# A change to a kernel

A Trainium2 kernel in Tile. Each change is traced through the code before it is run; then its result is given, and at the end why.

## The inputs

From the reference program:

~~~python
D_MODEL = 1024
BATCH = 1
SEQ = 512
DEPTH = 1
MLA_HEADS = 8
MLA_Q_LORA = 256
MLA_KV_LORA = 128
MLA_NOPE = 64
MLA_ROPE = 32
MLA_V = 64
MLA_QK = MLA_NOPE + MLA_ROPE
MLA_WIDTH = MLA_HEADS * MLA_V
ROPE_THETA = 10000.0
FOX_HEADS = 8
FOX_HEAD_DIM = 64
FOX_WIDTH = FOX_HEADS * FOX_HEAD_DIM
Q_BLOCK = 128
IN_SPLIT_SIZES = (MLA_Q_LORA, MLA_KV_LORA, MLA_ROPE, FOX_WIDTH, FOX_WIDTH, FOX_WIDTH, FOX_HEADS, D_MODEL, D_MODEL)
IN_COLS = MLA_Q_LORA + MLA_KV_LORA + MLA_ROPE + 3 * FOX_WIDTH + FOX_HEADS + 2 * D_MODEL
N_EXPERTS = 64
N_GROUPS = 8
TOPK_GROUPS = 4
TOP_K = 6
D_EXPERT = 256
D_SHARED = 256
ROUTED_SCALE = 2.5
EXPERT_BLOCK = 128
N_MOD = 6
NORM_EPS = 1e-6
NEG_INF = -1e30
kernel_name = 'adaln_mla_fox_gated_hybrid_moe'
_drawn_inputs = setup_inputs
def setup_inputs(seed: int = 0) -> dict:
    key = jax.random.key(seed)
    ks = jax.random.split(key, 25)
    L, D, E = DEPTH, D_MODEL, N_EXPERTS
    def gain(k, shape):
        return 1.0 + 0.02 * jax.random.normal(k, shape, jnp.float32)
    offset = jax.random.randint(ks[2], (BATCH, 1), 0, 1024, dtype=jnp.int32)
    return {
        'x': jax.random.normal(ks[0], (BATCH, SEQ, D), jnp.float32),
        'c': jax.random.normal(ks[1], (BATCH, D), jnp.float32),
        'positions': jnp.arange(SEQ, dtype=jnp.int32)[None, :] + offset,
        'w_mod': dense_init(ks[3], (L, D, N_MOD * D), D, 0.5),
        'b_mod': 0.02 * jax.random.normal(ks[4], (L, N_MOD * D), jnp.float32),
        'g_mix_norm': gain(ks[5], (L, D)),
        'w_in': dense_init(ks[6], (L, D, IN_COLS), D),
        'b_forget': 1.0 + 3.0 * jax.random.uniform(ks[7], (L, FOX_HEADS), jnp.float32),
        'g_q_lat': gain(ks[8], (L, MLA_Q_LORA)),
        'w_q_up': dense_init(ks[9], (L, MLA_Q_LORA, MLA_HEADS * MLA_QK), MLA_Q_LORA),
        'g_kv_lat': gain(ks[10], (L, MLA_KV_LORA)),
        'w_kv_up': dense_init(ks[11], (L, MLA_KV_LORA, MLA_HEADS * (MLA_NOPE + MLA_V)), MLA_KV_LORA),
        'w_o_mla': dense_init(ks[12], (L, MLA_WIDTH, D), MLA_WIDTH),
        'w_o_fox': dense_init(ks[13], (L, FOX_WIDTH, D), FOX_WIDTH),
        'w_out': dense_init(ks[14], (L, D, D), D),
        'g_ffn_norm': gain(ks[15], (L, D)),
        'w_router': dense_init(ks[16], (L, D, E), D),
        'b_router': 0.01 * jax.random.normal(ks[17], (L, E), jnp.float32),
        'w_exp_gate': dense_init(ks[18], (L, E, D, D_EXPERT), D),
        'w_exp_up': dense_init(ks[19], (L, E, D, D_EXPERT), D),
        'w_exp_down': dense_init(ks[20], (L, E, D_EXPERT, D), D_EXPERT),
        'w_sh_gate': dense_init(ks[21], (L, D, D_SHARED), D),
        'w_sh_up': dense_init(ks[22], (L, D, D_SHARED), D),
        'w_sh_down': dense_init(ks[23], (L, D_SHARED, D), D_SHARED),
        'g_final': gain(ks[24], (D,)),
    }
def setup_inputs(seed=0):
    import zlib
    import numpy as np
    out = dict(_drawn_inputs(seed))
    spreads = {}
    factors = {'g_mix_norm': 3.602,
     'g_q_lat': 8.0,
     'g_kv_lat': 7.517,
     'g_final': 8.437,
     'g_ffn_norm': 2.889}
    for name, (base, spread) in spreads.items():
        noise = np.random.default_rng([zlib.crc32(name.encode()), seed]).standard_normal(out[name].shape)
        drawn = base * np.exp(spread * noise) if base else spread * noise
        out[name] = __import__('jax').numpy.asarray(drawn.astype(out[name].dtype))
    for name, factor in factors.items():
        out[name] = (out[name] * factor).astype(out[name].dtype)
    return out
~~~

## The kernel

This version passes the check below. Parts that the changes do not touch are left out, as marked.

~~~python
import math
from contextlib import ExitStack
import numpy as np
import concourse.bass as bass
import concourse.tile as tile
from concourse import mybir
from concourse.bass import ds
F32 = mybir.dt.float32
F32R = mybir.dt.float32r
BF = mybir.dt.bfloat16
I32 = mybir.dt.int32
I16 = mybir.dt.int16
U32 = mybir.dt.uint32
AF = mybir.ActivationFunctionType
ALU = mybir.AluOpType
AX = mybir.AxisListType
PSUM = bass.MemoryType.PSUM
DRAM = bass.MemoryType.DRAM
D = 1024
S = 512
NT = S // 128
KD = D // 128
EPS = 1e-6
NEG = -1e30
MAGIC = 12582912.0
MAN, WB, LASTM = ["DVE", "Pool", "Activation"], 1, 1
WARM = 11, 26, 10
FILL = (3, 3, 4, 2, 2, 1)
SEEDED, LAG = 2, 2
GUB, KS, DLAG = 2, 4, 2
TG, NB, WIDE, NORD = 2, 1, 256, (0, 1)
SE = 2, 1, 1
PUSH, PUSH2 = (0, 1, 4), (0, 0, 2, 1)
EARLY = 1
SPL = (4, 7)
HOLD = 0
HREST = (1, 2, 3)
FOL = 1
SEQ = (((2, 3), ()), ((3, 3), ["n0"]), ((2, 2), ()), ((3, 2), ["s0", "n1", "r0"]), ((2, 1), ()), ((3, 1), ["s1", "p0", "r1"]),
# ... lines 40 to 47 stand in the diff
UNITS = [3] * E0 + [4] + [3] * 10 + [2] * 41 + [1] * 8
def make_layout():
    small = [r for r in range(E0, 64) if UNITS[r] == 1]
    big = [r for r in range(E0, 64) if UNITS[r] > 2]
    mid = [r for r in range(E0, 64) if UNITS[r] == 2]
    head = [r for e in range(E0) for r in (e, small.pop(0))]
    spread = []
    for group in (big, mid):
        spread += [((i + 0.5) / len(group), r) for i, r in enumerate(group)]
    ranks = head + [r for _, r in sorted(spread)] + small
    layout, at = [], 0
    for r in ranks:
        pieces, left = [], UNITS[r]
        while left:
            n = min(left, 4 - at % 4)
            pieces.append((at // 4, at % 4, n, UNITS[r] - left))
            at, left = at + n, left - n
        layout.append((r, pieces))
    assert at % 4 == 0
    return layout, at // 4
LAYOUT, TILES = make_layout()
def two_pi_parts():
    rest, parts = 2.0 * math.pi, []
    for _ in range(3):
        e = math.floor(math.log2(rest)) - 7
        q = math.floor(rest / 2.0 ** e) * 2.0 ** e
        parts.append(q)
        rest -= q
    return parts + [rest]
def build(ctx, tc, a, out, dbg=None):
    nc = tc.nc
    V, A, G, PE, SP = nc.vector, nc.scalar, nc.gpsimd, nc.tensor, nc.sync
# ... lines 80 to 89 left out
    ident = const.tile([128, 128], F32, name="ident")
    G.memset(ident, 1.0)
    G.affine_select(ident, ident, [[1, 128]], ALU.is_equal, 0.0, base=0, channel_multiplier=-1)
    ones = const.tile([128, 128], F32, name="ones")
    G.memset(ones, 1.0)
# ... lines 95 to 101 left out
    V.tensor_copy(identb, ident)
# ... lines 103 to 106 left out
    p1 = ExitStack()
    hpool = pool("hpool", stack=p1, side="right")
# ... lines 109 to 111 left out
    wpool = pool("wpool", 2, stack=p1, side="right")
# ... lines 113 to 118 left out
    def warm(n):
        for _ in range(n):
            PE.matmul(idle[:, 0:128], ident, ident, start=True, stop=True)
    warm(WARM[0])
    def mm3(o, l, r, start, stop):
        PE.matmul(o, l[0], r[0], start=start, stop=False)
        PE.matmul(o, l[1], r[0], start=False, stop=False)
        return PE.matmul(o, l[0], r[1], start=False, stop=stop)
# ... lines 127 to 137 left out
    def up_weights():
# ... lines 139 to 142 left out
        for k in range(2):
            nH = lambda t: t[:, k, 0:4].rearrange("p a (b c) -> p (a b) c", c=64)
            rH = lambda t: t[:, k, 4:6].rearrange("p a (b c) -> p (a b) c", c=32)
            s0 = lambda t: t[:, k, 6:8].rearrange("p a (b c) -> p (a b) c", c=32)[:, :, 0:16]
            s1 = lambda t: t[:, k, 6:8].rearrange("p a (b c) -> p (a b) c", c=32)[:, :, 16:32]
            for sel, src in ((nH, wq[:, k, :, 0:64]), (rH, wq[:, k, :, 64:96]),
                             (s0, wq[:, k, :, 80:96]), (s1, wq[:, k, :, 64:80])):
# ... lines 150 to 158 left out
    def rope_tables():
# ... lines 160 to 173 left out
        A.activation(sinT, ang, AF.Sin, scale=ropec[:, 1:2])
        A.activation(cosT, ang, AF.Sin, scale=0.5)
# ... lines 176 to 179 left out
    with ExitStack() as st:
# ... lines 181 to 205 left out
        A.activation(ce, crow, AF.Exp, scale=-1.0)
# ... lines 207 to 209 left out
        V.tensor_copy(cs, ce[:, :, None].to_broadcast([128, 8, 32]))
        sel4 = px.tile([128, 1], F32, name="sel4")
        V.tensor_reduce(sel4, ident[:, 0:128:32], AX.X, ALU.add)
        vps = tr_p.tile([128, S], F32, name="vps", tag="tr")
        PE.transpose(vps[:, 0:24], vec, ident[0:24, 0:24])
# ... lines 215 to 230 left out
        def shift_k(k):
            mk = mks.pop(k)
# ... lines 233 to 238 left out
        def hidden_k(k):
            if k:
                shift_k(k)
            tp = tr_p.tile([128, S], F32, name="tp", tag="tr")
            for i in range(NT):
                PE.transpose(tp[:, i * 128:(i + 1) * 128], x[:, i, k * 128:(k + 1) * 128], ident)
# ... lines 245 to 247 left out
            V.tensor_scalar(h, tp, ab[:, k, 1:2], ab[:, k, 0:1], op0=ALU.mult, op1=ALU.add)
# ... lines 249 to 279 left out
        for k in range(KD):
            if k + 1 < KD:
                if k + 2 < KD:
                    wm.append(load_k(k + 2))
# ... lines 284 to 299 left out
    def w_chunk(c0, n=256):
        w = wpool.tile([128, KD, n], F32, name="w", tag="raw")
        SP.dma_start(w, wiv[:, :, c0:c0 + n])
# ... lines 303 to 313 left out
    def mod_steps():
        def close(q, ms):
# ... lines 316 to 326 left out
            for g in range(2):
                PE.matmul(mp[g * 32:(g + 1) * 32], ones[:, 0:32], ms[:, g * 512:(g + 1) * 512], start=True, stop=True)
# ... lines 329 to 334 left out
        for q in range(2, 6):
            ms = modp.tile([128, D], F32, name="ms")
            for k in range(8):
# ... lines 338 to 345 left out
                else:
                    to = w if k else ms
                    if MODE[q - 2][k] == "a":
                        A.mul(to, w, by)
                    else:
                        G.tensor_tensor(to, w, by.to_broadcast([128, D]), ALU.mult)
# ... lines 352 to 361 left out
    def gate_steps(tag):
        for j in range(2):
            for b in range(2 - 2 * j, KD):
# ... lines 365 to 372 left out
                A.activation(gates[j][b], o, AF.Tanh, scale=0.5)
# ... lines 374 to 376 left out
    def fill(n):
        for _ in range(n):
# ... lines 379 to 391 left out
    for b in range(2):
        A.activation(gates[0][b], heads[4 + b], AF.Tanh, scale=0.5)
# ... lines 394 to 396 left out
    for m, (src, n) in enumerate(((sq[0], 256), (sq[2], 128))):
        for i in range(NT):
            PE.matmul(ssum[:, m * NT + i:m * NT + i + 1], src[:, i * 128:(i + 1) * 128], ones[:, 0:1],
# ... lines 400 to 405 left out
    for m, (srcs, gain) in enumerate((([q0, q1], gq), ([kv0], gkv))):
        rs = tr_p.tile([128, S], F32, name="rs", tag="tr")
        for i in range(NT):
            PE.matmul(rs[:, i * 128:(i + 1) * 128],
                      var[:, 1, m * NT + i:m * NT + i + 1].to_broadcast([128, 128]), ident, start=True, stop=True)
        rsb = lat.tile([128, S], F32, name=f"rs{m}")
        A.copy(rsb, rs)
        for j, src in enumerate(srcs):
# ... lines 414 to 418 left out
            normed.append((H, L))
# ... lines 420 to 426 left out
    SP.dma_start(kT[64:96], kp1[:, None, :].to_broadcast([32, 8, S]))
# ... lines 428 to 469 left out
    A.activation(fe[fr], fe[fr], AF.Exp, scale=-1.0)
    A.activation(fe[fr], fe[fr], AF.Ln, bias=1.0)
# ... lines 472 to 483 left out
    for j in range(2, 4):
        SP.dma_start(f(cumd[:, j]), ones[0:8, None, :].to_broadcast([8, 4, 128]))
# ... lines 486 to 492 left out
    def attention(logits, v, oH, oL, att):
        for b in range(4):
            PT = {}
            for h in (2 * b, 2 * b + 1):
                P = []
                for i in range(NT):
# ... lines 499 to 509 left out
                    P.append(p)
                for j in range(NT):
                    tp = tr_p.tile([128, S], F32, name="tp", tag="tr")
                    for i in range(j, NT):
                        PE.transpose(tp[:, (i - j) * 128:(i - j + 1) * 128], P[i][:, j * 128:(j + 1) * 128], ident)
                    m = (NT - j) * 128
                    pt = att.tile([128, m], F32, name="pt", tag=f"pt{j}", bufs=2)
                    if j % 2:
                        V.tensor_copy(pt[:, :m], tp[:, :m])
                    else:
                        A.copy(pt[:, :m], tp[:, :m])
# ... lines 521 to 531 left out
    modp = pool("modp", 1, stack=p1, side="right")
    steps = mod_steps()
    dump("omH", f(omH))
    for n, _ in enumerate(gate_iter):
        if n % GST == GST - 1:
            next(steps, None)
    def mod_fill():
        for _ in range(MODS):
# ... lines 540 to 548 left out
    for b in range(4):
# ... lines 550 to 555 left out
        for e in range(2):
            r, q, h = slice(e * 64, e * 64 + 64), slice(64 - e * 64, 128 - e * 64), 2 * b + e
            A.mul(qHL[r, h], o[r], 0.125)
# ... lines 559 to 566 left out
    for b in range(4):
# ... lines 568 to 573 left out
        tp = tr_p.tile([128, S], F32, name="tp", tag="tr")
        for i in range(NT):
            PE.transpose(tp[:, i * 128:(i + 1) * 128], vT[:, i * 128:(i + 1) * 128], ident)
        V.tensor_copy(vf[:, :, b * 128:(b + 1) * 128], tp.rearrange("p (i f) -> p i f", f=128))
    for _ in steps:
        pass
    dump("vf", vf)
    p1.close()
    wegv, weuv, wedv = a["w_exp_gate"][0], a["w_exp_up"][0], a["w_exp_down"][0]
    late = []
    def push():
        if late:
            late.pop(0)()
# ... lines 587 to 597 left out
    def load_expert(slot, e, parts=1, now=True):
# ... lines 599 to 606 left out
        for k in range(0, KD, KD // parts):
            for j, src in enumerate((wegv, weuv)):
                v = src[e].rearrange("o (p k) f -> (o p) k f", k=KD)
                moves.append((gu[:, j, k:k + KD // parts], v[:, k:k + KD // parts]))
        moves.append((dn, wedv[e].rearrange("o (p j) n -> (o p) j n", j=2)))
        for to, src in moves:
            if now:
                SP.dma_start(to, src)
            else:
                late.append(lambda to=to, src=src: SP.dma_start(to, src))
        return gu, dn
    WT, fixed = {}, [q for q, (rank, _) in enumerate(LAYOUT) if rank < E0]
# ... lines 619 to 646 left out
    def branch(wo, j, b, oH, oL):
        if (j, b) not in raw:
            branch_raw(wo, j, b)
        wH, wL = parts.pop((j, b), None) or branch_split(wo, j, b)
# ... lines 651 to 665 left out
    slots.append([pool("wpd", 1, side="right")] * 2)
# ... lines 667 to 684 left out
    slots.append([wpc, wpb])
# ... lines 686 to 690 left out
    for b in range(KD):
        if b in PUSH:
            push()
        if b in SPL:
            chunks.append(out_split(len(chunks)))
# ... lines 696 to 704 left out
    NE, STRIDE, FAR = 64, 640, 1 << 20
# ... lines 706 to 709 left out
    hs = keep.tile([128, 2, S], F32, name="hs")
# ... lines 711 to 721 left out
    G.iota(iota_e, pattern=[[1, NE]], base=0, channel_multiplier=0, allow_small_or_imprecise_dtypes=True)
# ... lines 723 to 727 left out
    before = rt.tile([128, 128], BF, name="before")
    G.affine_select(before, onesb, [[1, 128]], ALU.is_gt, 0.0, base=0, channel_multiplier=-1)
    ecol = rt.tile([128, 1], F32, name="ecol")
    G.iota(ecol, pattern=[[0, 1]], base=0, channel_multiplier=1, allow_small_or_imprecise_dtypes=True)
    tokid = rt.tile([128, NT], I32, name="tokid")
    G.iota(tokid, pattern=[[128, NT]], base=0, channel_multiplier=1)
    pays = [rt.tile([128, 6, 2], I32, name=f"pay{i}") for i in range(NT)]
    for i in range(NT):
        G.tensor_copy(pays[i][:, :, 0], tokid[:, i:i + 1].to_broadcast([128, 6]))
    pairs = rt.tile([128, NE], F32, name="pairs")
    G.tensor_tensor(pairs, ident[:, 0:NE], ident[:, NE:2 * NE], ALU.add)
    sel = rt.tile([128, NT, NE], BF, name="sel")
    table = dram.tile([NE * STRIDE, 2], I32, name="table")
    empty = rt.tile([128, 64, 2], I32, name="empty", tag="lgT")
    G.memset(empty[:, :, 0], FAR)
    G.memset(empty[:, :, 1], 0)
    scat = []
    np2 = pool("np2", 1, stack=nst)
    SP.dma_start(gmb, bc(modd[2 * D:3 * D]))
    for _ in range(PUSH2[0]):
        push()
    for i in range(2):
        SP.dma_start(acc[:, i], xr[:, i])
    for c in (2, 3):
        for _ in range(PUSH2[c - 1]):
            push()
        if c > 2:
            out_raw(c)
        chunks.append(out_split(c))
    for _ in range(PUSH2[3]):
        push()
    while late:
        push()
    SP.dma_start(ab2[:, 0], modd[4 * D:5 * D].rearrange("(p k) -> p k", k=KD))
    SP.dma_start(ab2[:, 1], modd[3 * D:4 * D].rearrange("(p k) -> p k", k=KD))
    for i in range(2, NT):
        SP.dma_start(acc[:, i], xr[:, i])
    for q in range(5):
# ... lines 766 to 772 stand in the diff
    def out_proj(i, c, W):
        t = slice(i % 2 * 128, i % 2 * 128 + 128)
        mH, mL = mg[i // 2]
        n = slice(c * 256, c * 256 + 256)
        o = mm_p.tile([128, S], F32, name="o", tag="mm")
        for k in range(KD):
            last[0] = mm3(o[:, :256], (mH[:, k, t], mL[:, k, t]), (W[0][:, k], W[1][:, k]), k == 0, k == KD - 1)
        tt = np2.tile([128, 256], F32, name="tt")
        V.tensor_tensor(tt, o[:, :256], gmb[:, n], ALU.mult)
        (G if i < 2 else V).tensor_tensor(acc[:, i, n], acc[:, i, n], tt, ALU.add)
    def modulate(eng, out, src, k):
        if eng is A:
            A.activation(out, src, AF.Identity, bias=ab2[:, 1, k:k + 1], scale=ab2[:, 0, k:k + 1])
        else:
            V.tensor_scalar(out, src, ab2[:, 0, k:k + 1], ab2[:, 1, k:k + 1], op0=ALU.mult, op1=ALU.add)
    def norm2(i):
        t = slice(i * 128, (i + 1) * 128)
        h2p = np2.tile([128, KD, 128], F32, name="h2p", bufs=2)
        A.activation(h2p.rearrange("p k f -> p (k f)"), acc[:, i], AF.Square, accum_out=st2[:, 0, i:i + 1])
        V.tensor_scalar(st2[:, 0, i:i + 1], st2[:, 0, i:i + 1], 1.0 / D, EPS, op0=ALU.mult, op1=ALU.add)
        pows[i] = G.tensor_tensor(st2[:, 1, i:i + 1], st2[:, 0, i:i + 1], mh[:, 0:1], ALU.pow)
        V.tensor_scalar(h2p.rearrange("p k f -> p f k"), acc[:, i].rearrange("p (f k) -> p f k", k=KD),
                        st2[:, 1, i:i + 1], None, op0=ALU.mult)
        SP.dma_start(h2d[t], h2p.rearrange("p k f -> p (k f)"))
        for g in range(2):
            tp = tr_p.tile([128, S], F32, name="tp", tag="tr")
            for k in range(4):
                PE.transpose(tp[:, k * 128:(k + 1) * 128], h2p[:, g * 4 + k], ident)
            for k in range(4):
                modulate(V if i > 2 and k % 2 else A, h2T[:, g * 4 + k, t], tp[:, k * 128:(k + 1) * 128], g * 4 + k)
    r_ = lambda shape, dt, name: rt.tile(shape, dt, name=name)
    scores, picks, places, pows, chosen = {}, {}, {}, {}, []
    def score(i):
# ... lines 806 to 814 left out
        sc = rt.tile([128, NE], F32, name="sc", bufs=2)
        A.activation(sc, lg[:, :NE], AF.Exp, scale=-1.0)
        scores[i] = sc
    def route(i):
        sc = scores.pop(i)
        V.tensor_scalar(sc, sc, 1.0, None, op0=ALU.add)
        V.reciprocal(sc, sc)
        ch = r_([128, 8, 8], F32, "ch")
        V.tensor_tensor(ch, sc.rearrange("p (g e) -> p g e", e=8), brow.rearrange("p (g e) -> p g e", e=8), ALU.add)
        g8 = r_([128, 8, 8], F32, "g8")
        for g in range(8):
            V.max(g8[:, g], ch[:, g])
        gs = r_([128, 8], F32, "gs")
        V.tensor_tensor(gs, g8[:, :, 0], g8[:, :, 1], ALU.add)
        ga, gb = gs[:, :, None].to_broadcast([128, 8, 8]), gs[:, None, :].to_broadcast([128, 8, 8])
        ahead = r_([128, 8, 8], F32, "ahead")
        even = r_([128, 8, 8], F32, "even")
        V.tensor_tensor(ahead, gb, ga, ALU.is_gt)
        V.tensor_tensor(even, gb, ga, ALU.is_ge)
        V.copy_predicated(ahead, low8, even)
        gr = r_([128, 8], F32, "gr")
        V.tensor_reduce(gr, ahead, AX.X, ALU.add)
        kept = r_([128, 8], I32, "kept")
        V.tensor_scalar(kept, gr, float(4) - 0.5, None, op0=ALU.is_lt)
        chm = rt.tile([128, 8, 8], F32, name="chm")
        (V if CHM else G).memset(chm, NEG)
        V.copy_predicated(chm, kept[:, :, None].to_broadcast([128, 8, 8]), ch)
        m8 = r_([128, 8], F32, "m8")
        ix = r_([128, 8], U32, "ix")
        chf = chm.rearrange("p g e -> p (g e)")
        V.max(m8, chf)
        V.max_index(ix, m8, chf)
        ixf = rt.tile([128, 8], F32, name=f"ixf{i}")
        V.tensor_copy(ixf, ix)
        oh = rt.tile([128, 6, NE], BF, name="oh", bufs=2)
        V.tensor_tensor(oh, iota_e[:, None, :].to_broadcast([128, 6, NE]),
                        ixf[:, 0:6, None].to_broadcast([128, 6, NE]), ALU.is_equal)
        with nc.allow_low_precision(reason="zeros and ones"):
            V.tensor_reduce(sel[:, i], oh.rearrange("p j e -> p e j"), AX.X, ALU.add)
        ohs = r_([128, 6, NE], F32, "ohs")
        V.tensor_tensor(ohs, oh, sc[:, None, :].to_broadcast([128, 6, NE]), ALU.mult)
        g6 = r_([128, 2, 6], F32, "g6")
        V.tensor_reduce(g6[:, 0], ohs, AX.X, ALU.add)
        gsum = r_([128, 2], F32, "gsum")
        V.tensor_reduce(gsum[:, 0:1], g6[:, 0], AX.X, ALU.add)
        V.reciprocal(gsum[:, 1:2], gsum[:, 0:1])
        pay = pays[i]
        V.tensor_scalar(f(pay[:, :, 1]), g6[:, 0], gsum[:, 1:2], 2.5, op0=ALU.mult, op1=ALU.mult)
        picks[i] = oh, ixf, pay
    def place(i):
        oh, ixf, pay = picks.pop(i)
        pos = mm_p.tile([128, S], F32, name="pos", tag="mm")
        for q in range(i):
            m = PE.matmul(pos[:, :NE], onesb, sel[:, q], start=(q == 0), stop=False)
            if q == 0 and FOL:
                follow(m, last[0])
        m = PE.matmul(pos[:, :NE], before, sel[:, i], start=(i == 0), stop=True)
        if FOL:
            follow(m, last[0])
        ohs = r_([128, 6, NE], F32, "ohs")
        at = rt.tile([128, 6], F32, name=f"at{i}")
        V.tensor_tensor(ohs, oh, pos[:, None, :NE].to_broadcast([128, 6, NE]), ALU.mult)
        V.tensor_reduce(at, ohs, AX.X, ALU.add)
        adr = rt.tile([128, 6], I32, name=f"adr{i}")
        V.scalar_tensor_tensor(adr, ixf[:, 0:6], float(STRIDE), at, op0=ALU.mult, op1=ALU.add)
        places[i] = adr, pay
        chosen.append((ixf, at, pay))
    def scatter(i):
        adr, pay = places.pop(i)
        for j in range(6):
            d = G.indirect_dma_start(out=table, out_offset=bass.IndirectOffsetOnAxis(ap=adr[:, j:j + 1], axis=0),
                                     in_=pay[:, j], in_offset=None)
            if i in PW:
                follow(d, pows[PW[i]])
            for e in scat:
                tc.declare_no_dep(d.ins, e.ins, reason="every entry has its own row")
            scat.append(d)
    wsg, wsd = shared
    def shared_in(g, blocks=range(2)):
        t = slice(g * 256, g * 256 + 256)
        for b in blocks:
            og = s_p.tile([128, S], F32, name="og", tag="s")
            ou = s_p.tile([128, S], F32, name="ou", tag="s")
            for j, o in ((0, og), (1, ou)):
                for k in range(KD):
                    m = PE.matmul(o[:, :256], wsg[:, j, k, b * 128:(b + 1) * 128], h2T[:, k, t],
# ... lines 901 to 916 stand in the diff
        for i in range(2):
            out_proj(i, c, chunks[c])
    for c in (1, 0):
        out_raw(c)
        chunks[c] = out_split(c)
    WT[fixed[2]] = load_expert(3, slice(2, 3))
    for (i, c), todo in SEQ:
        out_proj(i, c, chunks[c])
        for fn, j in todo:
            {"n": norm2, "s": score, "c": scatter, "r": route, "p": place, "h": lambda j: shared_in(j // 2, [j % 2])}[fn](j)
    SP.dma_start(gfb, bc(modd[5 * D:6 * D]))
    WT[fixed[3]] = load_expert(4, slice(3, 4))
    krow = rt.tile([128, NE], F32, name="krow")
    V.tensor_scalar(krow, iota_e, -1.0, float(NE - 1), op0=ALU.mult, op1=ALU.add)
    V.tensor_scalar(krow[:, 0:E0], krow[:, 0:E0], 1e6, None, op0=ALU.add)
    kcol = rt.tile([128, 1], F32, name="kcol")
    G.tensor_scalar(kcol, ecol, -1.0, float(NE - 1), op0=ALU.mult, op1=ALU.add)
    G.tensor_scalar(kcol[0:E0], kcol[0:E0], 1e6, None, op0=ALU.add)
    cr = mm_p.tile([128, S], F32, name="cr", tag="mm")
    cc = mm_p.tile([128, S], F32, name="cc", tag="mm")
    for i in range(NT):
        PE.matmul(cr[:, :NE], onesb, sel[:, i], start=(i == 0), stop=(i == NT - 1))
    for i in range(NT):
        PE.matmul(cc[0:NE, 0:1], sel[:, i], onesb[:, 0:1], start=(i == 0), stop=(i == NT - 1))
    cnt = rt.tile([NE, 4], F32, name="cnt")
    rowk = rt.tile([128, NE], F32, name="rowk")
    V.scalar_tensor_tensor(rowk, cr[:, :NE], float(NE), krow, op0=ALU.mult, op1=ALU.add)
    V.tensor_copy(cnt[:, 0:1], cc[0:NE, 0:1])
    V.scalar_tensor_tensor(cnt[:, 1:2], cnt[:, 0:1], float(NE), kcol[0:NE], op0=ALU.mult, op1=ALU.add)
    cmpk = rt.tile([NE, NE], F32, name="cmpk")
    V.scalar_tensor_tensor(cmpk, rowk[0:NE], cnt[:, 1:2], ones[0:NE, 0:NE], op0=ALU.is_gt, op1=ALU.mult,
                           accum_out=cnt[:, 2:3])
    ohr = rt.tile([NE, NE], F32, name="ohr")
    V.tensor_scalar(ohr, iota_e[0:NE], cnt[:, 2:3], None, op0=ALU.is_equal)
    pm = mm_p.tile([128, S], F32, name="pm", tag="mm")
    PE.matmul(pm[0:1, :NE], ecol[0:NE], ohr, start=True, stop=True)
    sched = keep.tile([1, 2, NE], I32, name="sched")
    V.tensor_copy(sched[:, 0], pm[0:1, :NE])
    V.tensor_scalar(sched[:, 1], pm[0:1, :NE], float(STRIDE), None, op0=ALU.mult)
    first_pieces = [(rank, u, n, r) for rank, pieces in LAYOUT for T, u, n, r in pieces if T == 0]
    holds = np2.tile([128, 8, 128], F32, name="h2p", bufs=2)
    steps = holds[:, NT]
    small = holds[:, NT + 1]
    V.tensor_scalar(steps[:, 0:NE], iota_e, 1.0, None, op0=ALU.add)
    V.tensor_scalar(steps[:, NE:128], iota_e, 1.0 + NE, None, op0=ALU.add)
    tokv = small[:, 0:NT]
    V.tensor_copy(tokv, tokid)
    V.tensor_scalar(tokv, tokv, -float(FAR), None, op0=ALU.add)
    who, gcol = [], []
    for j, (rank, u, n, r) in enumerate(first_pieces):
        if rank < E0:
            who.append(float(rank))
        else:
            ep = mm_p.tile([128, S], F32, name="ep", tag="mm")
            PE.matmul(ep[:, 0:1], ecol[0:NE].to_broadcast([NE, 128]), ohr[:, rank:rank + 1], start=True, stop=True)
            who.append(small[:, 8 + j:9 + j])
            V.tensor_copy(who[-1], ep[:, 0:1])
        for i, (ixf, at, pay) in enumerate(chosen):
            pc = small[:, 16 + j * NT + i:17 + j * NT + i]
            p1 = small[:, 64 + i * 6:70 + i * 6]
            if j == 0:
                V.tensor_scalar(p1, at, 1.0, None, op0=ALU.add)
            V.scalar_tensor_tensor(small[:, 96:102], ixf[:, 0:6], who[j], p1, op0=ALU.is_equal, op1=ALU.mult,
                                   accum_out=pc)
# ... lines 981 to 988 stand in the diff
        for j, (rank, u, n, r) in enumerate(first_pieces):
            for i, (ixf, at, pay) in enumerate(chosen):
                gc = small[:, 32 + j * NT + i:33 + j * NT + i]
                V.scalar_tensor_tensor(small[:, 104:110], ixf[:, 0:6], who[j], f(pay[:, :, 1]), op0=ALU.is_equal,
                                       op1=ALU.mult, accum_out=gc)
                for v in range(u, u + n):
                    PE.matmul(gt[v * 32:v * 32 + 32, 0:1], holds[:, i, v * 32:v * 32 + 32], gc, start=(i == 0),
                              stop=(i == NT - 1))
        V.tensor_copy(f(tb[:, 0, 1:2]), gt[:, 0:1])
    ovr = rt.tile([NE, 8], F32, name="ovr")
    ov2 = rt.tile([NE, 2, NE], F32, name="ov2")
    G.memset(ovr[:, 0:1], 32.0 * UNITS[-1])
    for r in range(1, NE):
        step = 32.0 * (UNITS[r - 1] - UNITS[r])
        if step:
            V.tensor_scalar(ovr[:, 7:8], cnt[:, 2:3], r - 0.5, step, op0=ALU.is_lt, op1=ALU.mult)
            V.tensor_tensor(ovr[:, 0:1], ovr[:, 0:1], ovr[:, 7:8], ALU.add)
    V.tensor_tensor(ovr[:, 1:2], cnt[:, 0:1], ovr[:, 0:1], ALU.subtract)
    V.tensor_scalar(ov2[:, 0, 0:4], iota_e[0:NE, 0:4], 128.0, None, op0=ALU.mult)
    V.scalar_tensor_tensor(ov2[:, 1, 0:4], ov2[:, 0, 0:4], ovr[:, 1:2], ones[0:NE, 0:4], op0=ALU.is_lt,
                           op1=ALU.mult, accum_out=ovr[:, 2:3])
    nbb = rt.tile([NE, 1], BF, name="nbb")
    V.tensor_copy(nbb, ovr[:, 2:3])
    ob = mm_p.tile([128, S], F32, name="ob", tag="mm")
    PE.matmul(ob[0:NE, 0:1], before[0:NE, 0:NE], nbb, start=True, stop=True)
    V.tensor_copy(ovr[:, 3:4], ob[0:NE, 0:1])
    V.tensor_tensor(ovr[:, 4:5], ovr[:, 3:4], ovr[:, 2:3], ALU.add)
# ... lines 1016 to 1020 left out
    V.tensor_tensor(ov2[:, 1], ov2[:, 1], ov2[:, 0], ALU.mult)
    om = mm_p.tile([128, S], F32, name="om", tag="mm")
    PE.matmul(om[0:1, 0:NE], ecol[0:NE], ov2[:, 0], start=True, stop=True)
    om2 = mm_p.tile([128, S], F32, name="om2", tag="mm")
    PE.matmul(om2[0:1, 0:NE], ones[0:NE, 0:1], ov2[:, 1], start=True, stop=True)
    om3 = mm_p.tile([128, S], F32, name="om3", tag="mm")
    PE.matmul(om3[0:1, 0:1], ones[0:NE, 0:1], ovr[:, 2:3], start=True, stop=True)
    over = keep.tile([1, 2, NE], I32, name="over")
    nover = keep.tile([1, 1], I32, name="nover")
    V.tensor_copy(over[:, 0], om[0:1, :NE])
    V.tensor_copy(over[:, 1], om2[0:1, :NE])
    V.tensor_copy(nover, om3[0:1, 0:1])
    first_gates()
    for j in HREST:
        shared_in(j // 2, [j % 2])
    dump("x2", acc)
    dump("h2T", h2T)
    dump("sched", sched)
    if dbg and "table" in dbg:
        SP.dma_start(dbg["table"], table)
    nst.close()
    ps.close()
    work = pool("work")
    mo_p = pool("mo_p", 2, space=PSUM)
    for name, w, dt, n in (("yH", D, F32R, 2), ("yL", D, F32R, 2), ("oht", S, F32R, 2), ("ys", S, F32, 1),
                           ("iota_t", S, I16, 1), ("hid", 256, F32, 1), ("hT", 256, F32, 1), ("tokf", 1, F32, 6),
                           ("xT", D, F32, 1)):
# ... lines 1048 to 1054 stand in the diff
    order.__enter__()
    def load_slots(q):
        rank, pieces = LAYOUT[q]
        if all(T == 0 for T, *_ in pieces):
            return
        o = rank * STRIDE if rank < E0 else SP.value_load(sched[0:1, 1, rank:rank + 1], min_val=0,
                                                          max_val=(NE - 1) * STRIDE)
        for T, u, n, r in pieces:
            if T == 0:
                continue
            src = table[o + r * 32:o + (r + n) * 32] if rank < E0 else table[ds(o + r * 32, n * 32)]
            SP.dma_start(tb[u * 32:(u + n) * 32, T], src)
    tail = [q for q, (_, pieces) in enumerate(LAYOUT) if pieces[-1][0] == TILES - 1]
    def get_expert(q):
        if q not in WT:
            rank = LAYOUT[q][0]
            e = ds(SP.value_load(sched[0:1, 0, rank:rank + 1], min_val=0, max_val=NE - 1), 1)
            where[q] = free.pop(0)
            WT[q] = [load_gu(where[q], e, 2 if q == NE - 1 else 1), None]
            late.append((q, e))
            while len(late) > DLAG and late[0][0] not in tail:
                next_dn()
        return WT[q]
    def next_dn():
        q, e = late.pop(0)
        WT[q][1] = load_dn(where[q], e)
    def fetch(T, x):
        last[0] = G.indirect_dma_start(out=x, out_offset=None, in_=h2d,
                             in_offset=bass.IndirectOffsetOnAxis(ap=tb[:, T, 0:1], axis=0),
                             bounds_check=S - 1, oob_is_err=False)
# ... lines 1085 to 1095 stand in the diff
        return work.tile([128, KD, 128], F32, name="xT")
    def first(groups, xT, ks=range(KD), gu=None):
        if gu is None:
            gu = mo_p.tile([128, S], F32, name="gu", tag="gu", bufs=GUB)
        for part in groups:
            for k in ks:
                for lo, n, (w, _) in part:
                    last[0] = PE.matmul(gu[lo:lo + n], xT[:, k, lo:lo + n], w[:, :, k], start=(k == 0),
                                        stop=(k == KD - 1))
        return gu,
    def hide(gu):
        hid = work.tile([128, 256], F32, name="hid")
        A.activation(hid, gu[:, 0:256], AF.Silu)
        V.tensor_tensor(hid, hid, gu[:, 256:512], ALU.mult)
        return hid
    def turn_hidden(hid):
        tp = mo_p.tile([128, S], F32, name="tp", tag="ht", bufs=1)
        hv = hid.rearrange("p (f j) -> p j f", j=2)
        for j in range(2):
            PE.transpose(tp[:, j * 128:(j + 1) * 128], hv[:, j], ident)
        hT = work.tile([128, 2, 128], F32, name="hT")
        A.copy(hT, tp[:, 0:256].rearrange("p (j t) -> p j t", j=2))
        return hT
    def spread(tokf):
        oht = work.tile([128, S], F32R, name="oht", bufs=2)
        V.tensor_scalar(oht, iota_t, tokf, None, op0=ALU.is_equal)
        yH = work.tile([128, D], F32R, name="yH", bufs=2)
        yL = work.tile([128, D], F32R, name="yL", bufs=2)
        return oht, yH, yL
    def expert_out(n, T, ents, hT, state, wide=512):
        _, yH, yL = state
        c = slice(n * 512, n * 512 + 512)
        y = mo_p.tile([128, S], F32, name="y", tag="y")
        for j in range(2):
            for lo, m, (_, w) in ents:
                last[0] = PE.matmul(y[lo:lo + m], hT[:, j, lo:lo + m], w[:, j, c], start=(j == 0), stop=(j == 1))
        ys = work.tile([128, S], F32, name="ys")
        blocks = [slice(b, b + wide) for b in range(0, 512, wide)]
        for b in blocks:
            V.scalar_tensor_tensor(ys[:, b], y[:, b], f(tb[:, T, 1:2]), gfb[:, c][:, b], op0=ALU.mult, op1=ALU.mult)
        return [split(yH[:, c][:, b], yL[:, c][:, b], ys[:, b], A, V) for b in blocks]
    def tile_work(T, ents, xT, tokf, middle=(), hidden=None):
        hid = hidden or hide(*first([ents], xT))
        for fn in middle[:1]:
            fn()
        hT = turn_hidden(hid)
        for fn in middle[1:2]:
            fn()
        while any(w[1] is None for _, _, w in ents):
            next_dn()
        state = spread(tokf)
        for n in range(2):
            expert_out(n, T, ents, hT, state)
            for fn in middle[2 + n:3 + n]:
                fn()
        return state
    def combine(state, rows=range(NT), tags=(("cb", 1), ("y", 2), ("y", 2)), cols=(slice(0, 512), slice(512, 1024))):
        at = 0
        for c in cols:
            for i in rows:
                tag, bufs = tags[at % len(tags)]
                at += 1
                o = mo_p.tile([128, S], F32, name="o", tag=tag, bufs=bufs)
                for q, (oht, yH, yL) in enumerate(state):
                    m = PE.matmul(o, oht[:, i * 128:(i + 1) * 128], yH[:, c], start=(q == 0), stop=False)
# ... lines 1161 to 1169 stand in the diff
                    if q not in seen:
# ... lines 1171 to 1183 stand in the diff
    for step, q in ((t[0], int(t[1])) for t in ENTRY.split()):
        if step == "s":
            load_slots(q)
        elif step == "f":
            toks[q] = fetch(q, xg[q])
        elif step == "e":
            where[q], rank = free.pop(0), LAYOUT[q][0]
            e = ds(SP.value_load(sched[0:1, 0, rank:rank + 1], min_val=0, max_val=NE - 1), 1)
            gu = slots[where[q]][0].tile([128, 2, KD, 256], F32, name="gu", tag=f"gu{where[q]}")
            WT[q] = [gu, None]
            entry[q] = gu, e
        elif step in "gu":
            gu, e = entry[q]
            j = "gu".index(step)
            SP.dma_start(gu[:, j], (wegv, weuv)[j][e].rearrange("o (p k) f -> (o p) k f", k=KD))
        elif step == "d":
            WT[q][1] = load_dn(where[q], entry[q][1])
    late.append((3, entry[3][1]))
    follow(G.iota(iota_t, pattern=[[1, S]], base=0, channel_multiplier=0), last[0])
    def turn_next(T, parts):
        if parts[0] == 0:
            todo[T] = tile_ents(T), new_xT()
        turn(xg[T % 3], todo[T][1], parts)
        if parts[-1] == 1 and T + 3 < TILES:
            toks[T + 3] = fetch(T + 3, xg[T % 3])
    todo = {}
# ... lines 1210 to 1220 stand in the diff
        ents, xT = todo.pop(T)
        pair = []
        if T % 2 == 0:
            pair, full = full, []
        ahead, more = T + 1 < TILES - 1, T + 2 < TILES
        if ahead:
            gu, = first([todo[T + 1][0]], todo[T + 1][1], range(KS))
        box = []
        def rest():
            if ahead:
                first([todo[T + 1][0]], todo[T + 1][1], range(KS, KD), gu)
                box.append(hide(gu))
            if more:
                turn_next(T + 2, (0,))
            if pair:
                combine(pair)
        middle = lambda: None, rest, lambda: more and turn_next(T + 2, (1,))
        full.append(tile_work(T, ents, xT, toks.pop(T), middle, hidden=hidden))
        hidden = box.pop() if box else None
        if T == TILES - 4:
            SP.dma_start(gfin[0:1], a["g_final"].rearrange("(o n) -> o n", o=1))
            for c in halves:
                o = mo_p.tile([128, S], F32, name="gfo", tag="y")
                PE.matmul(o, ones[0:1, 0:128], gfin[0:1, c], start=True, stop=True)
                A.copy(gfin[:, c], o)
    combine(full)
    T = TILES - 1
    ents, xT = todo.pop(T)
    late_dn = []
    for q, e in late:
        WT[q][1] = slots[where[q]][1].tile([128, 2, D], F32, name="dn", tag=f"dn{where[q]}")
        late_dn.append((WT[q][1], wedv[e].rearrange("o (p j) n -> (o p) j n", j=2)))
    for c in halves:
        for to, src in late_dn:
# ... lines 1255 to 1258 left out
    groups = [ents[i:i + TG] for i in range(0, len(ents), TG)]
    hid = hide(*first(groups, xT))
    sums = []
    def seed(n):
        for _ in range(n):
            i = len(sums)
            tag, bufs = (("tr", 2), ("tr", 2), ("cb", 1), ("gu", GUB))[i]
            sums.append(mo_p.tile([128, S], F32, name="fo", tag=tag, bufs=bufs))
            follow(PE.matmul(sums[i], ident, acc[:, i, halves[1]], start=True, stop=False), last[0])
    seed(SE[0])
    hT = turn_hidden(hid)
    state = spread(toks.pop(T))
    seed(SE[1])
    expert_out(0, T, ents, hT, state, WIDE)
    seed(SE[2])
    outs = [xg[T % 3], xg[(T - 1) % 3]]
    outs += [work.tile([128, D], F32, name="yo", tag=tag, bufs=n) for tag, n in (("xT", 1), ("yH", 2))]
    def square(i, n, src):
        return A.activation(outs[i][:, halves[n]], src, AF.Square, scale=1.0 / 32.0, accum_out=fs[:, n, i:i + 1])
    for i in range(NT):
        if i == NB:
            lows = expert_out(1, T, ents, hT, state, WIDE)
# ... lines 1281 to 1283 left out
        else:
            follow(m, last[0])
            follow(d, lows[-1])
# ... lines 1287 to 1302 left out
    for i in range(NT):
        follow(A.copy(acc[:, i, halves[1]], sums[i]), sq)
    def finish_more(state):
        ys = [xg[(TILES - 1) % 3], xg[(TILES - 2) % 3]]
        ys += [work.tile([128, D], F32, name="yo", tag=tag, bufs=n) for tag, n in (("xT", 1), ("yH", 2))]
        def scale(i):
# ... lines 1309 to 1314 left out
        for i in range(NT):
            combine(state, [i])
            scale(i)
# ... lines 1318 to 1322 left out
    with tc.For_i(0, n_over, 1) as b:
# ... lines 1324 to 1326 left out
        ents = [(0, 128, load_expert(free[0], ds(e, 1)))]
        tokf = fetch(TILES, xg[(TILES - 1) % 3])
        xT = new_xT()
        turn(xg[(TILES - 1) % 3], xT)
        finish_more([tile_work(TILES, ents, xT, tokf)])
# ... lines 1332 to 1358 left out
~~~

## The check

Each version is built for the chip and then run in the instruction-level simulator with its race detector on. The run must end, and the outputs must be finite and agree with the reference within bounds. A version can fail by a data race, a semaphore race, a deadlock, NaN or inf, wrong values, a read of memory that it has not written, or a refusal by the build. The simulator fills memory that was never written with NaN and refuses most reads of bytes that still belong to an earlier tile. Tile gives a tile its slot at its first write; tiles of one tag take their slots in the order in which the code first writes them, while other ready work may be reordered; a deadlock over slots is found when the kernel is built.

## Change 1, to the kernel above

~~~diff
--- before.py
+++ after.py
@@ -40,8 +40,8 @@
        ((2, 0), ()), ((3, 0), ["n2", "n3", "c0", "p1", "s2", "s3", "c1", "r2", "p2", "c2", "r3", "h0", "p3", "c3"]))
 SEQ = [(p, [(t[0], int(t[1])) for t in todo]) for p, todo in SEQ]
 PW = {0: 3, 1: 3}
-CHM, SOB, SOC = 0, 2, 2
-ENTRY = "e1 g1 u1 f0 d1 s2 s3 f1 s4 s5 s6 s7 s8 e3 g3 u3"
+CHM, SOC = 0, 1
+ENTRY = "e1 g1 u1 f0 s2 s3 d1 f1 s4 e3 g3 u3"
 BYACT, HALVES = 1, 2
 MODS, GST, MODE = 2, 8, ["vvvvvvvv"] * 4
 E0 = 4
@@ -766,7 +766,7 @@
         SP.dma_start(table.rearrange("(p q r) c -> q p r c", p=128, q=5)[q], empty)
     SP.dma_start(brow, bc(a["b_router"][0], NE))
     SP.dma_start(wr, a["w_router"][0].rearrange("(p k) e -> p k e", k=KD))
-    last = [None]
+    last = [None, None]
     def follow(second, first):
         tc.add_manual_dep(second.ins, first.ins.name, mybir.DependencyInfo(
             mybir.DependencyClass.NoSync, mybir.DependencyReason.DATA), reason="the order on the engine")
@@ -901,16 +901,17 @@
                                   start=(k == 0), stop=(k == KD - 1))
                     if k == 0 and g == 0 and 2 * b + j >= HOLD:
                         follow(m, last[0])
-            A.activation(hs[:, b, t], og[:, :256], AF.Tanh, scale=0.5)
+            last[1] = A.activation(hs[:, b, t], og[:, :256], AF.Tanh, scale=0.5)
             V.scalar_tensor_tensor(hs[:, b, t], hs[:, b, t], 1.0, og[:, :256], op0=ALU.add, op1=ALU.mult)
             V.scalar_tensor_tensor(hs[:, b, t], hs[:, b, t], 0.5, ou[:, :256], op0=ALU.mult, op1=ALU.mult)
-    def shared_out(rows):
-        for i in rows:
-            for n in range(2):
+    def shared_out(blocks):
+        for i, n in blocks:
+            if 1:
                 o = mo_p.tile([128, S], F32, name="so", tag="y")
                 for b in range(2):
-                    PE.matmul(o, hs[:, b, i * 128:(i + 1) * 128], wsd[:, b, n * 512:(n + 1) * 512],
-                              start=(b == 0), stop=(b == 1))
+                    m = PE.matmul(o, hs[:, b, i * 128:(i + 1) * 128], wsd[:, b, n * 512:(n + 1) * 512],
+                                  start=(b == 0), stop=(b == 1))
+                    follow(m, turned[0])
                 c = slice(n * 512, n * 512 + 512)
                 V.tensor_tensor(acc[:, i, c], acc[:, i, c], o, ALU.add)
     for c in range(4):
@@ -981,8 +982,8 @@
             V.tensor_scalar(holds[:, i, u * 32:(u + n) * 32], steps[:, r * 32:(r + n) * 32], pc, None,
                             op0=ALU.is_equal)
     tk = mm_p.tile([128, S], F32, name="tk", tag="mm")
-    for i in range(NT):
-        PE.matmul(tk[:, 0:1], holds[:, i], tokv[:, i:i + 1], start=(i == 0), stop=(i == NT - 1))
+    for i in range(NT)[::-1]:
+        PE.matmul(tk[:, 0:1], holds[:, i], tokv[:, i:i + 1], start=(i == NT - 1), stop=(i == 0))
     V.tensor_scalar(tb[:, 0, 0:1], tk[:, 0:1], float(FAR), None, op0=ALU.add)
     def first_gates():
         gt = mm_p.tile([128, S], F32, name="gt", tag="mm")
@@ -1048,7 +1049,9 @@
         work.tile([128, w], dt, name=name, bufs=n)
     xg = [work.tile([128, D], F32, name=f"xg{j}") for j in (1, 0)][::-1] + [hs.rearrange("p b t -> p (b t)")]
     for j in range(2):
-        G.memset(xg[j], 0.0)
+        m = A.mul(xg[j].rearrange("p (k t) -> p k t", t=128), ones[:, None, :].to_broadcast([128, KD, 128]), 0.0)
+        if j == 0:
+            follow(last[1], m)
     iota_t = work.tile([128, S], I16, name="iota_t")
     where, free, entry = dict(zip(fixed, (2, 1, 3, 4))), [5, 0], {}
     order = tc.manual_schedule(engines={mybir.EngineType.SP})
@@ -1085,11 +1088,13 @@
         tokf = work.tile([128, 1], F32, name="tokf", bufs=6)
         follow(G.tensor_copy(tokf, tb[:, T, 0:1]), last[0])
         return tokf
+    turned = [None]
     def turn(x, xT, parts=range(2)):
         for g in parts:
             tp = mo_p.tile([128, S], F32, name="tp", tag="tr")
             for k in range(4):
-                PE.transpose(tp[:, k * 128:(k + 1) * 128], x[:, (g * 4 + k) * 128:(g * 4 + k + 1) * 128], ident)
+                turned[0] = PE.transpose(tp[:, k * 128:(k + 1) * 128], x[:, (g * 4 + k) * 128:(g * 4 + k + 1) * 128],
+                                         ident)
             for k in range(4):
                 modulate(V if g else A, xT[:, g * 4 + k], tp[:, k * 128:(k + 1) * 128], g * 4 + k)
     def new_xT():
@@ -1161,9 +1166,9 @@
                     PE.matmul(o, oht[:, i * 128:(i + 1) * 128], yL[:, c], start=False, stop=(q == len(state) - 1))
                 d = V.tensor_tensor(acc[:, i, c], acc[:, i, c], o, ALU.add)
         return m, d
-    AHEAD, seen = 9, set()
+    AHEAD, seen = 5, set()
     def tile_ents(T):
-        ents = []
+        ents, more = [], []
         for q, (rank, pieces) in enumerate(LAYOUT):
             for t, u, n, r in pieces:
                 if t == T:
@@ -1171,13 +1176,15 @@
                         seen.add(q)
                         if q:
                             free.append(where[q - 1])
-                        if q + AHEAD < NE:
-                            load_slots(q + AHEAD)
+                        more.append(q + AHEAD)
                     w = get_expert(q)
                     while n:
                         m = 2 if u % 2 == 0 and n >= 2 else 1
                         ents.append((u * 32, m * 32, w))
                         u, n = u + m, n - m
+        for q in more:
+            if q < NE:
+                load_slots(q)
         return ents
     assert not late
     toks = {}
@@ -1210,11 +1217,11 @@
     full = []
     halves = [slice(0, 512), slice(512, 1024)]
     gfin = xg[(TILES - 3) % 3]
-    shared_out(range(SOB))
+    blocks = [(i, n) for i in range(NT) for n in range(2)]
     turn_next(0, (0, 1))
-    shared_out(range(SOB, SOC))
+    shared_out(blocks[:SOC])
     hidden = hide(*first([todo[0][0]], todo[0][1]))
-    shared_out(range(SOC, NT))
+    shared_out(blocks[SOC:])
     toks[2] = fetch(2, xg[2])
     turn_next(1, (0, 1))
     for T in range(TILES - 1):
~~~

### Trace

1. Hunks in order.
 a. Constants: `SOB` goes, `SOC` becomes 1. `ENTRY` loads slot lists 2, 3 and 4 only; before it loaded 2 to 8.
 b. `last` gains a second cell.
 c. `shared_in` records its Tanh in `last[1]`. `shared_out` takes (i, n) pairs and ties each matmul to `turned[0]`; PSUM tag "y", `hs`, `wsd`, `acc`.
 d. The `tk` accumulation runs i = 3..0, with start at 3 and stop at 0.
 e. `xg[0]`, `xg[1]` are zeroed by `A.mul` of a broadcast `ones`; `follow(last[1], m)` for j = 0.
 f. `turn` records its last transpose in `turned[0]`; tag "tr".
 g. `AHEAD` goes from 9 to 5, and `load_slots` moves to the end of `tile_ents`; `tb` rows.
 h. The `shared_out` calls become `blocks[:1]` and `blocks[1:]`.

2. Names. Is `SOB` still read? Its two uses, `range(SOB)` and `range(SOB, SOC)`, are both replaced. `turned` is a free variable of `shared_out`, assigned at `turned = [None]` before the first call. That first call comes after `turn_next(0, (0, 1))`, so the cell holds a transpose and not None. `last[1]` is set by the `shared_in` calls of `HREST`, before `A.mul`. All names are bound.

3. `tk`. First trip i = 3: `start=(i == NT - 1)` is true. Trips 2 and 1: neither flag. Trip 0: stop. One group in one column, first matmul with start, as the Trainium skill's PSUM page requires. The sum has the same four terms, one nonzero per row at most. This closes.

4. `shared_out`. The pairs run (0,0), (0,1), ... (3,1): eight blocks, `blocks[:1]` one and `blocks[1:]` seven, so each piece of `acc` gets its addition once. Each "so" tile is released by its `V.tensor_tensor`. The NoSync edge goes from a later matmul to an earlier transpose, both on PE; `turned[0]` remains the last transpose of tile 0 until `turn_next(1, ...)`, which is written after. Could the edge wait on something `shared_out` must produce? Tile 0's transposes need `xg[0]`, its fetch and a "tr" slot, none of them from tag "y". No cycle.

5. Zeroing. `ones` is in `const` and was filled by `G.memset(ones, 1.0)`, so 1.0 × 0.0 gives 0. Both views are [128, 8, 128] in SBUF, legal for ScalarE. `follow(last[1], m)` makes the earlier-written Tanh come after the later-written `m`. Does `m` depend on that Tanh? The Tanh reads `og` in PSUM and writes `hs` in `keep`; `m` writes `xg[0]` in `work`, which can only be waiting for SBUF tiles of closed pools. The readers of those (the `holds` and `h2T` matmuls, routing work) need no result of the last Tanh; its only users are the two VectorE lines on `hs`. The pool definitions are left out, but the printed lines show no cycle. `xg[2]` is `hs`, finite, and is fetched into after the last `shared_out`.

6. `AHEAD`. The layout must be worked out by hand. `E0` is 4; `UNITS` is four 3s, one 4, ten 3s, forty-one 2s, eight 1s. `head` is rank 0, small, rank 1, small, rank 2, small, rank 3, small. So q0 (3 units) and q1 (1) fill tile 0; q2, q3 tile 1; q4, q5 tile 2; q6, q7 tile 3, with q7 at u = 3, partitions 96 to 127. Total 16 + 120 = 136 units, 34 tiles.

7. Who writes `tb[:, T]` before each `fetch(T)`? The `ENTRY` order is s2, s3, then f1: tile 1 is complete. f0 reads tile 0, written from `tk`. s4 follows.
 `turn_next(0, (0, 1))` calls `tile_ents(0)`: q0 and q1 are new, `more` = [5, 6], and `load_slots(5)`, `load_slots(6)` are issued at its end. Tile 2 then has q4 and q5, so the explicit `toks[2] = fetch(2, xg[2])` is served.

8. Does the same trip fetch anything else? Yes: `if parts[-1] == 1 and T + 3 < TILES:` holds with T = 0, so `toks[T + 3] = fetch(T + 3, xg[T % 3])` is `fetch(3, xg[0])`. Tile 3 needs q6 and q7. The lists loaded by then are 2, 3, 4, 5, 6. q7 comes only from q2 + 5, in `tile_ents(1)`, called by `turn_next(1, (0, 1))`, which is written later.
 So `ap=tb[:, T, 0:1]` with T = 3 reads partitions 96 to 127 before any printed write of them, and `G.tensor_copy(tokf, tb[:, T, 0:1])` copies the same rows. Tile orders accesses as written: the later `load_slots(7)` becomes a write after these reads and cannot supply them. In the earlier version s7 stood in `ENTRY`.

9. Does moving the loads to the end of `tile_ents` matter? They still precede the fetch in `turn_next`; it is the distance that falls short. A second trip: `turn_next(1, ...)` has q2, q3 and loads 7 and 8, then fetches tile 4. The spread begins with mid ranks at 0.5/41 = 0.0122 and 1.5/41 = 0.0366, ahead of the first big one at 0.5/11 = 0.0455. So tile 4 is q8 (2 units) and q9 (2 units). q9 is loaded in `tile_ents(2)`, later again: partitions 64 to 127 of `tb[:, 4]` are unwritten at `fetch(4)`. T = 2 loads 9 and 10; tile 5 is q10 alone (4 units), which is served.

10. Could the rows hold something harmless? The allocation of `tb` and any fill of it are in lines left out. No printed line writes `tb[:, 3]` or `tb[:, 4]` except `load_slots`. Were there a fill, the tokens of q7 and q9 would still be missed, since `tokf` is copied before the list arrives and `oht` is built from it: finite but wrong sums.

11. Weighing. The reversed ACT edge, the `tk` order and the `shared_out` edges stand. The certain fault, on every schedule, is `fetch(3)` ahead of `load_slots(7)`, repeated at `fetch(4)` ahead of `load_slots(9)`. The first thing expected is a read of `tb` rows never written, used as gather indices; wrong values are the second possibility, if those rows hold an unseen fill.

Verdict before the run: it reads memory that it has not written, or goes out of bounds (chance of passing: 4 in 100).

### Result

The version read memory that it had not written, or went out of bounds.

~~~text
RuntimeError: Attempt to read data for sbuf tensor tb_3452 (id: 496) accessed memory that's potentially conflicting with
  - gate13_89 (line 106, 
~~~

## Trying a fix

Step 8 found this, and step 9 its repeat: `tb_3452` is the `tb` that `fetch(3)` reads, and `gate13_89` held the bytes earlier; the message is cut at "line 106,". The tail needs distance 7: tile 30 ends in q56, tile 33 in q63. Hence `AHEAD = 7`, with q5 and q6 in `ENTRY`.

~~~diff
--- before.py
+++ after.py
@@ -42,5 +42,5 @@
 PW = {0: 3, 1: 3}
 CHM, SOC = 0, 1
-ENTRY = "e1 g1 u1 f0 s2 s3 d1 f1 s4 e3 g3 u3"
+ENTRY = "e1 g1 u1 f0 s2 s3 d1 f1 s4 e3 g3 u3 s5 s6"
 BYACT, HALVES = 1, 2
 MODS, GST, MODE = 2, 8, ["vvvvvvvv"] * 4
@@ -1167,5 +1167,5 @@
                 d = V.tensor_tensor(acc[:, i, c], acc[:, i, c], o, ALU.add)
         return m, d
-    AHEAD, seen = 5, set()
+    AHEAD, seen = 7, set()
     def tile_ents(T):
         ents, more = [], []
~~~

`tile_ents(0)` now loads q7 and q8, `tile_ents(1)` q9 and q10, so tiles 3 and 4 are complete before their fetches. Among two-unit lists three tiles advance q by at most 6, and the last step from q56 to q63 by 7. No tile grows. The remaining risk is a hidden fault in the zeroing edge or the `shared_out` edges, which the trace found free of cycles. Chance of passing: 90 in 100.

The patched version passed the check.

The run confirms that the version with `AHEAD = 7` and the longer `ENTRY` passes the check; it was not run on a chip. It cures the fault: the lists a fetch needs are now written before it. It gives up part of the shorter distance, 7 where the change wanted 5, and keeps `load_slots` at the end of `tile_ents`. The zeroing edge, the `tk` order and the `shared_out` edges passed along with it but were not tested alone. That 6 would be too small at the tail rests on the layout arithmetic, not on a run.

## Why change 1 failed

The deciding rule is the stated check on bytes that still belong to an earlier tile; the order comes from the code, where a load written after a fetch cannot supply it. Before the change, `ENTRY` up to s8 protected the same fetch, and with `AHEAD` 9 also `fetch(4)`. A chip would be harmed too (not run): stale words serve as gather indices and token ids, so tokens in q7's and q9's lists get wrong or lost sums.

The trace in hindsight. Step 8 decided it, and step 9's second case recounts correctly. The patched version has neither shortfall.

The message names `tb` but neither its rows nor the reading instruction; that the first short read is `fetch(3)` comes from the layout and the written order. Step 10 left open whether an unseen line fills `tb`; the message settles that for the bytes read, which still belonged to an earlier tile. Step 5 rested partly on left-out pool definitions. The patched version keeps the reversed ScalarE edge, the `tk` order and the `shared_out` edges, and it passed with them, which agrees with steps 3, 4 and 5. The trace tried only the first trips; the tail needs one more list of distance than they do.

To carry over. When a change shortens a prefetch distance or a preload list, compare, for the first trips and for the tail, the last list loaded with the last list that the furthest-ahead consumer reads; here the loads reached q6 when tile 3 needed q7.
